# A change to a kernel

A Trainium2 kernel in Tile. Each change is traced through the code before it is run; then its result is given, and at the end why.

## The inputs

From the reference program:

~~~python
D_MODEL = 2048
BATCH = 1
SEQ = 512
DEPTH = 2
D_MIX = D_MODEL
CONV_W = D_MIX // 4
CONV_K = 3
SB_HEADS = 8
SB_HD = 128
SB_W = SB_HEADS * SB_HD
SB_BLOCK = 128
GLA_HEADS = 4
GLA_W = D_MIX - CONV_W - SB_W
GLA_DV = GLA_W // GLA_HEADS
GLA_DK = GLA_DV // 2
GLA_LR = 16
GLA_TAU = 16.0
GLA_CHUNK = 64
EPS = 1e-6
IN_SPLITS = (CONV_W,) * 4 + (SB_W,) * 4 + (GLA_HEADS * GLA_DK,) * 2 + (GLA_W,) * 2 + (GLA_LR,)
N_IN = sum(IN_SPLITS)
kernel_name = "hybrid_conv_stickbreak_gla_parallel"
_drawn_inputs = setup_inputs
def setup_inputs(seed: int = 0) -> dict:
    key = jax.random.key(seed)
    ks = jax.random.split(key, 12)
    f32 = jnp.float32
    n = lambda k, shape: jax.random.normal(k, shape, f32)
    x = n(ks[0], (BATCH, SEQ, D_MODEL))
    norm_g = 1.0 + 0.02 * n(ks[1], (DEPTH, D_MODEL))
    w_in = n(ks[2], (DEPTH, D_MODEL, N_IN)) * D_MODEL ** -0.5
    conv_w = n(ks[3], (DEPTH, CONV_K, CONV_W)) * CONV_K ** -0.5
    conv_b = 0.02 * n(ks[4], (DEPTH, CONV_W))
    sb_qn_g = 1.0 + 0.02 * n(ks[5], (DEPTH, SB_HD))
    sb_kn_g = 1.0 + 0.02 * n(ks[6], (DEPTH, SB_HD))
    gla_w_up = n(ks[7], (DEPTH, GLA_LR, GLA_HEADS * GLA_DK)) * GLA_LR ** -0.5
    gla_b_up = 0.02 * n(ks[8], (DEPTH, GLA_HEADS * GLA_DK))
    gla_on_g = 1.0 + 0.02 * n(ks[9], (DEPTH, GLA_DV))
    w_out = n(ks[10], (DEPTH, D_MIX, D_MODEL)) * (D_MIX ** -0.5) * 0.5
    return {"x": x, "norm_g": norm_g, "w_in": w_in, "conv_w": conv_w, "conv_b": conv_b,
            "sb_qn_g": sb_qn_g, "sb_kn_g": sb_kn_g, "gla_w_up": gla_w_up, "gla_b_up": gla_b_up,
            "gla_on_g": gla_on_g, "w_out": w_out}
def setup_inputs(seed=0):
    import zlib
    import numpy as np
    out = dict(_drawn_inputs(seed))
    spreads = {}
    factors = {'norm_g': 4.135,
     'conv_b': 26.472,
     'sb_qn_g': 35.278,
     'sb_kn_g': 35.661,
     'gla_b_up': 63.602,
     'gla_on_g': 64.0}
    for name, (base, spread) in spreads.items():
        noise = np.random.default_rng([zlib.crc32(name.encode()), seed]).standard_normal(out[name].shape)
        drawn = base * np.exp(spread * noise) if base else spread * noise
        out[name] = __import__('jax').numpy.asarray(drawn.astype(out[name].dtype))
    for name, factor in factors.items():
        out[name] = (out[name] * factor).astype(out[name].dtype)
    return out
~~~

## The kernel

This version passes the check below. Parts that the changes do not touch are left out, as marked.

~~~python
import concourse.bass as bass
import concourse.tile as tile
from concourse import bass_isa, mybir
from concourse._compat import with_exitstack
F32 = mybir.dt.float32
F16 = mybir.dt.float16
BF16 = mybir.dt.bfloat16
I32 = mybir.dt.int32
U8 = mybir.dt.uint8
AF = mybir.ActivationFunctionType
ALU = mybir.AluOpType
AX = mybir.AxisListType
LNEXP = "natural_log_exp_and_others"
PSUM = bass.MemoryType.PSUM
DRAM = bass.MemoryType.DRAM
P = 128
EPS = 1e-6
TAU = 16.0
XBITS = 8.0
RED = bass_isa.ReduceOp
CV_H, CV_B, CV_C, CV_G = 0, 512, 1024, 1536
SB_Q, SB_K, SB_V, SB_G = 2048, 3072, 4096, 5120
GL_Q, GL_K, GL_V, GL_G, GL_LR = 6144, 6400, 6656, 7168, 7680
QUICK = ((3, 4, 6), (3, 4, 5, 6))
CHUNKS = ((((3, 0), (2, 512)), (3, 2)), (((0, 0), (1, 128)), (0, 1)))
@with_exitstack
def hybrid_trunk(ctx, tc, x, norm_g, w_in, conv_w, conv_b, sb_qn_g, sb_kn_g,
                 gla_w_up, gla_b_up, gla_on_g, w_out, out):
    nc = tc.nc
    V, S, G, T = nc.vector, nc.scalar, nc.gpsimd, nc.tensor
    depth, D = norm_g.shape
    seq = x.shape[1]
    KT = D // P
    NT = seq // P
    HK = KT // 2
    GW = 256
    LR = 16
    GX = GW + LR
    NG = D // GW
    const = ctx.enter_context(tc.tile_pool(name="const", bufs=1))
    stage = ctx.enter_context(tc.tile_pool(name="stage", bufs=2))
    wpool = ctx.enter_context(tc.tile_pool(name="wpool", bufs=3))
    big = ctx.enter_context(tc.tile_pool(name="big", bufs=4))
    work = ctx.enter_context(tc.tile_pool(name="work", bufs=2))
    small = ctx.enter_context(tc.tile_pool(name="small", bufs=2))
    psp = ctx.enter_context(tc.tile_pool(name="psp", bufs=3, space=PSUM))
    psz = ctx.enter_context(tc.tile_pool(name="psz", bufs=2, space=PSUM))
    psm = ctx.enter_context(tc.tile_pool(name="psm", bufs=1, space=PSUM))
    dram = ctx.enter_context(tc.tile_pool(name="dram", bufs=1, space=DRAM))
    uid = [0]
    def nm(s):
        uid[0] += 1
        return f"{s}_{uid[0]}"
    def sm(n, tag, bufs=None):
        return small.tile([P, n], F32, tag=tag, name=nm(tag), bufs=bufs)
    def wk(shape, tag, bufs=None, dt=F32):
        return work.tile(shape, dt, tag=tag, name=nm(tag), bufs=bufs)
    def newbig(tag, shape, dt):
        return big.tile(shape, dt, tag="big", name=nm(tag))
    def bank(pool, tag):
        return pool.tile([P, 512], F32, tag=tag, name=nm("ps" + tag))
    def bank2():
        return psz.tile([P, 2, 512], F32, tag="z", name=nm("psz"))
    S.preload_act_table_set(LNEXP)
    xin = x.rearrange("b s d -> (b s) d")
    xs = dram.tile([seq, D], F32, tag="xs", name="xs")
    xt = [newbig("x", [P, 2, D], F32) for _ in range(2)]
    def xload(t):
        nc.sync.dma_start(xt[t // 2][:, t % 2, :], xin[t * P:(t + 1) * P, :])
    grow = wk([4, D // 4], "e")
    nc.sync.dma_start(grow, norm_g[0].rearrange("(r c) -> r c", r=4))
    ngr = const.tile([P, depth, KT], F32, tag="ngr", name="ngr")
    S.dma_start(ngr, norm_g.rearrange("l (p k) -> p l k", k=KT))
    xload(0)
    order = tc.manual_schedule(engines={mybir.EngineType.DVE, mybir.EngineType.Activation})
    order.__enter__()
    ones = const.tile([P, 1], F32, tag="ones", name="ones")
    V.memset(ones, 1.0)
    epst = const.tile([P, 1], F32, tag="epst", name="epst")
# ... lines 80 to 88 left out
    ident = const.tile([P, P], F32, tag="ident", name="ident")
    V.tensor_scalar(ident, colno, pno, None, ALU.is_equal)
    LEV = [64, 32, 16, 8, 4, 2, 1, 0]
    masks = const.tile([P, len(LEV), P], U8, tag="masks", name="masks")
    def make_masks():
        bits = wk([P, 2, P], "e", dt=I32)
        V.tensor_copy(bits[:, 0, :], colno)
        V.tensor_copy(bits[:, 1, :], pno.to_broadcast([P, P]))
        V.tensor_tensor(bits[:, 0, :], bits[:, 0, :], bits[:, 1, :], ALU.bitwise_xor)
        far = bits[:, 1, :].bitcast(F32)
        V.tensor_copy(far, bits[:, 0, :])
        V.tensor_scalar(bits[:, 1, :], bits[:, 1, :], 0x7F800000, None, ALU.bitwise_and)
        for li, h in enumerate(LEV):
            V.tensor_scalar(masks[:, li, :], far, float(h), None, ALU.is_equal)
    avg = const.tile([P, 1], F32, tag="avg", name="avg")
    G.memset(avg, 1.0 / P)
    HT = P // 2
    def gains(l):
        gb = [wk([P, D // 2], "g") for _ in range(2)]
        for h in range(2):
            S.dma_start(gb[h], norm_g[l, h * (D // 2):(h + 1) * (D // 2)].partition_broadcast(P))
        return gb
    NP = depth * (12 + 4 + 1 + 1 + 2 + 1)
# ... lines 112 to 126 left out
    par = const.tile([P, NP], F32, tag="par", name="par")
    def pcol(k, i):
        return par[:, base[k] + i:base[k] + i + 1]
    def allmax(src, n, tag):
        gm = sm(n, tag + "gm")
        G.partition_all_reduce(gm, src, P, RED.absmax)
        return gm
    def pow2(dst, m, lift, tag):
        c = sm(dst.shape[-1], tag + "pc")
        V.tensor_scalar(c, m, 2.0 ** -90, None, ALU.max)
        V.tensor_scalar(c.bitcast(I32), c.bitcast(I32), 0x7F800000, None, ALU.bitwise_and)
        V.tensor_scalar(dst, c, 2.0 ** lift, None, ALU.mult)
    def rsqrt(dst, src, scale, n, tag):
        r0 = sm(n, tag + "r0")
        S.activation(r0, src, AF.Ln, scale=scale, bias=epst)
        S.activation(r0, r0, AF.Exp, scale=-0.5)
        m = sm(n, tag + "rm")
        V.tensor_scalar(m, src, scale, EPS, ALU.mult, ALU.add)
        t = sm(n, tag + "rt")
        V.scalar_tensor_tensor(t, r0, -0.5, r0, ALU.mult, ALU.mult)
        V.tensor_tensor(t, t, m, ALU.mult)
        V.scalar_tensor_tensor(dst, t, 1.5, r0, ALU.add, ALU.mult)
    identb = const.tile([P, P], BF16, tag="identb", name="identb")
# ... lines 150 to 152 left out
    def gain_bits(i):
        S.activation(g3[:, i, :], grow, AF.Copy)
        if i < 2:
            V.tensor_tensor(grow, grow, g3[:, i, :], ALU.subtract)
    gps_ = [bank2(), bank2()]
    def spread(h):
        for a in range(2):
            r = 2 * h + a
            for i in range(3):
                T.matmul(gps_[h][:, a, :], identb[:4, r:r + 1].to_broadcast([4, P]), g3[:, i, :], start=i == 0,
                         stop=i == 2)
    def gain_copy(h):
        gb.append(wk([P, D // 2], "g"))
        S.activation(gb[h], gps_[h].rearrange("p a c -> p (a c)"), AF.Copy)
    xun = const.tile([P, depth], F32, tag="xun", name="xun")
    kg = const.tile([P, depth, P], F32, tag="kg", name="kg")
    zun = const.tile([P, depth], F32, tag="zun", name="zun")
    nzun = const.tile([P, depth], F32, tag="nzun", name="nzun")
    nbu = const.tile([P, depth, 2], F32, tag="nbu", name="nbu")
    onmax = const.tile([P, depth], F32, tag="onmax", name="onmax")
    gmx = sm(depth, "gmx")
    gain_bits(0)
    V.tensor_reduce(gmx, ngr, AX.X, ALU.max, apply_absolute_value=True)
# ... lines 176 to 186 left out
    xsc = const.tile([P, depth], F32, tag="xsc", name="xsc")
# ... lines 188 to 190 left out
    cmask = const.tile([P, P], BF16, tag="cmask", name="cmask")
    V.tensor_scalar(cmask, colno, pno, -1e30, ALU.is_ge, ALU.mult)
    after = const.tile([P, P], BF16, tag="after", name="after")
# ... lines 194 to 199 left out
            V.tensor_reduce(onmax[:, l:l + 1], pcol("on", l), AX.X, ALU.max, apply_absolute_value=True)
# ... lines 201 to 225 left out
        for gi in range(NG):
# ... lines 227 to 232 left out
    def load(i):
        with tc.high_priority():
            load_(i)
    staged, whole, peak, scales = {}, {}, {}, {}
    def junk(n):
        return wk([P, HK * GX], "junk", 1, dt=U8)[:, :n]
    def fetch(i):
        l, src, cols = specs[i]
        staged[i] = st = []
        whole[i] = stage.tile([P, KT, GX], F32, tag="st", name=nm("st"))
# ... lines 243 to 251 left out
    def wmax(i, h):
        n = sum(c[1] for c in specs[i][2])
        if h == 0:
            peak[i] = sm(2, "wm")
        S.activation(junk(HK * n).rearrange("p (k n) -> p k n", k=HK), staged[i][h][:, :, :n], AF.Square,
                     accum_out=peak[i][:, h:h + 1])
    def wscale(i):
# ... lines 259 to 276 left out
        u = sm(1, "wu", bufs=6)
        V.tensor_tensor(u, p2, mixun[l] if src is w_out else xun[:, l:l + 1], ALU.mult)
        loaded[i] = ([], u)
        scales[i] = sc
    def wpeak0(part):
        if part == 0:
            peak[0] = sm(3, "wm0")
        if part < 2:
            ks = slice(0, HK) if part == 0 else slice(HK // 2, HK)
            n = (ks.stop - ks.start) * GW
            S.activation(junk(n).rearrange("p (k n) -> p k n", n=GW), staged[0][part][:, ks, :GW], AF.Square,
                         accum_out=peak[0][:, part:part + 1])
        else:
            V.tensor_reduce(peak[0][:, 2:3], staged[0][1][:, :HK // 2, :GW], AX.XY, ALU.max,
                            apply_absolute_value=True)
    def whi0(h, q, eng):
        if q == 0:
            wh = wpool.tile([P, HK, GX], F16, tag="wh", name=nm("wh"))
            wl = wpool.tile([P, HK, GX], F16, tag="wl", name=nm("wl"))
            loaded[0][0].append((wh, wl))
        wh = loaded[0][0][h][0]
        ks = slice(q * (HK // 2), (q + 1) * (HK // 2))
        if eng is S:
            S.activation(wh[:, ks, :GW], staged[0][h][:, ks, :GW], AF.Copy, scale=scales[0])
        else:
            V.tensor_scalar(wh[:, ks, :GW], staged[0][h][:, ks, :GW], scales[0], None, ALU.mult)
    lasthi = {}
    def whi(i, h):
        n = sum(c[1] for c in specs[i][2])
        wh = wpool.tile([P, HK, GX], F16, tag="wh", name=nm("wh"))
        wl = wpool.tile([P, HK, GX], F16, tag="wl", name=nm("wl"))
        lasthi[i] = S.activation(wh[:, :, :n], staged[i][h][:, :, :n], AF.Copy, scale=scales[i])
        loaded[i][0].append((wh, wl))
    def wlo(i, h):
        n = sum(c[1] for c in specs[i][2])
        wh, wl = loaded[i][0][h]
        V.scalar_tensor_tensor(wl[:, :, :n], staged[i][h][:, :, :n], scales[i], wh[:, :, :n], ALU.mult, ALU.subtract)
    def load_(i):
        with tc.issue_after(lasthi[i - 1].ins):
            for h in range(2):
                wmax(i, h)
        wscale(i)
        if i in quick:
            wsums(i)
            return
        for h in range(2):
            whi(i, h)
            wlo(i, h)
    def wsums(i):
        sc = scales[i]
        b11, b12, b21, b22 = (whole[i][:, r::2, c * P:(c + 1) * P] for r in range(2) for c in range(2))
        room = []
        def split(b):
            if not room:
                if len(loaded[i][0]) < 6:
                    a = [wpool.tile([P, HK, GX], F16, tag=t, name=nm(t)).rearrange("p k c -> p (k c)")
                         for t in ("wh", "wl")]
                    room.extend([p_[:, n * HK * P:(n + 1) * HK * P] for p_ in a] for n in range(2))
                else:
                    room.append([wk([P, HK * P], t, dt=F16) for t in ("e", "ga")])
            h_, l_ = (a.rearrange("p (k c) -> p k c", c=P) for a in room.pop(0))
            hi = S.activation(h_, b, AF.Copy, scale=sc)
            V.scalar_tensor_tensor(l_, b, sc, h_, ALU.mult, ALU.subtract)
            loaded[i][0].append((h_, l_))
            return hi
        split(b11)
        split(b22)
        V.tensor_tensor(b22, b12, b22, ALU.add)
        V.tensor_tensor(b12, b11, b12, ALU.add)
        V.tensor_tensor(b11, b11, b22, ALU.add)
        split(b11)
        lasthi[i] = split(b22)
        split(b21)
        split(b12)
        V.tensor_tensor(b21, b11, b21, ALU.add)
        split(b21)
    def weights():
        i = cursor[0]
        cursor[0] += 1
        if i + 2 < len(specs):
            with tc.high_priority():
                fetch(i + 2)
        if i and i + 1 < len(specs):
            load(i + 1)
        return loaded.pop(i)
    fetch(0)
    for t in range(1, NT):
        xload(t)
    fetch(1)
    for dst, ap in rows:
        nc.sync.dma_start(dst, ap)
    ssq = sm(NT * NG, "ssq").rearrange("p (t g) -> p t g", g=NG)
    xscale = {}
    def xnorm(l, t):
        tot = ssq[:, t, 0:1]
        if l:
            tot = sm(1, "xtot")
            V.tensor_reduce(tot, ssq[:, t, :], AX.X, ALU.add)
        rstd = sm(1, "xrstd")
        rsqrt(rstd, tot, 1.0 / D, 1, "x")
        rs_ = sm(1, "xrs")
        V.tensor_tensor(rs_, rstd, xsc[:, l:l + 1], ALU.mult)
        xscale[t] = rs_
    def xgain(t, h):
        xv = xt[t // 2][:, t % 2, h * (D // 2):(h + 1) * (D // 2)]
        V.scalar_tensor_tensor(xv, xv, xscale[t], gb[h], ALU.mult, ALU.mult)
    xps = {}
    def xhigh(t, h, dst):
        xv = xt[t // 2][:, t % 2, :]
        xps[t, h] = ps = bank2().rearrange("p a (k c) -> p (a k) c", c=P)
        for i in range(HK):
            k = h * HK + i
            T.matmul(ps[:, i, :], xv[:, k * P:(k + 1) * P], ident, start=i % 4 == 0, stop=True, is_transpose=True,
                     skip_group_check=True)
        S.activation(dst[0][:, t, h * HK:(h + 1) * HK, :], ps, AF.Copy)
    def xlow(t, h, dst, on_pe):
        ps = xps.pop((t, h))
        xh, xl = (a[:, t, h * HK:(h + 1) * HK, :] for a in dst)
        if not on_pe:
            V.tensor_tensor(xl, ps, xh, ALU.subtract)
            return
        for i in range(0, HK, 4):
            T.matmul(ps[:, i:i + 4, :], negi, xh[:, i:i + 4, :], start=False, stop=True, skip_group_check=True)
        S.activation(xl, ps, AF.Copy)
    def xprep(l, t, dst):
        xnorm(l, t)
        for h in range(2):
            xgain(t, h)
            if t >= NT // 2:
                xhigh(t, h, dst)
                xlow(t, h, dst, False)
                continue
            xv = xt[t // 2][:, t % 2, h * (D // 2):(h + 1) * (D // 2)]
            parts = wk([P, 2, D // 2], *((("raw", 1), ("qp", 1))[h] if t else ("th", 2)), F16)
            S.activation(parts[:, 0], xv, AF.Copy)
            V.tensor_tensor(parts[:, 1], xv, parts[:, 0], ALU.subtract)
            for i in range(2):
                nc.sync.dma_start_transpose(dst[i][:, t, h * HK:(h + 1) * HK, :], parts[:, i])
    def halves(tag):
        return [newbig(tag, [P, NT, KT, P], F16) for _ in range(2)]
    mix = halves("x")
    def xsquare(t):
        S.activation(junk(D), xt[t // 2][:, t % 2, :], AF.Square, accum_out=ssq[:, t, 0:1])
# ... lines 420 to 445 left out
    xsquare(2)
    xlow(1, 0, mix, False)
    xlow(1, 1, mix, False)
    xnorm(0, 2)
    xgain(2, 0)
# ... lines 451 to 457 left out
    xgain(3, 1)
    xlow(2, 0, mix, False)
    xlow(2, 1, mix, False)
    wmax(1, 1)
    wscale(1)
    xhigh(3, 0, mix)
    xhigh(3, 1, mix)
    whi(1, 0)
    xlow(3, 0, mix, False)
    xlow(3, 1, mix, False)
    wlo(1, 0)
    whi(1, 1)
    wlo(1, 1)
    make_masks()
    order.__exit__(None, None, None)
    for l in range(depth):
        last = l == depth - 1
        xh, xl = mix
        def project_cols():
            w, u = weights()
            ps = [bank(psp, "p") for _ in range(2)]
            for h in range(2):
                wh, wl = w[h]
                for c, o in enumerate(ps):
                    cs = slice(c * P, (c + 1) * P)
                    for kk in range(HK):
                        k = h * HK + kk
                        st_ = (h == 0 and kk == 0)
                        en = (h == 1 and kk == HK - 1)
                        T.matmul(o, wh[:, kk, cs], xh[:, :, k, :], start=st_, stop=False)
                        T.matmul(o, wh[:, kk, cs], xl[:, :, k, :], start=False, stop=False)
                        T.matmul(o, wl[:, kk, cs], xh[:, :, k, :], start=False, stop=en)
            return ps, u
        def tok_mm(o, ah, al, w, t, k, n, st_, en):
            wh, wl = w[k // HK]
            kk = k % HK
            T.matmul(o, ah[:, t, k, :], wh[:, kk, :n], start=st_, stop=False, skip_group_check=True)
            T.matmul(o, ah[:, t, k, :], wl[:, kk, :n], start=False, stop=False, skip_group_check=True)
            T.matmul(o, al[:, t, k, :], wh[:, kk, :n], start=False, stop=en, skip_group_check=True)
        def project_toks(ah, al, late=()):
            w, u = weights()
            ps = [bank(psp, "p") for _ in range(2)]
            rounds = [[k for k in range(h * HK, (h + 1) * HK) if k not in late] for h in range(2)] + [list(late)]
            lastk = [q for q in rounds if q][-1][-1]
            for ks in rounds:
                for t in range(NT):
                    o = ps[t // 2][:, (t % 2) * GW:(t % 2 + 1) * GW]
                    for k in ks:
                        tok_mm(o, ah, al, w, t, k, GW, k == 0 and t % 2 == 0, k == lastk)
            return ps, u
        def msums():
            parts = [[wk([P, 2, HK, P], tag, bufs, F16) for _ in range(2)] for tag, bufs in
                     (("zw", None), ("v", None), ("th", 2))]
            parts.append([wk([P, 2, HK, P], tag, 1, F16) for tag in ("raw", "qp")])
            if last:
                room = [newbig("x", [P, 4, HK, P], F32)[:, n] for _ in range(2) for n in range(3)]
            for t in range(2):
                (h11, h12), (h21, h22), (l11, l12), (l21, l22) = (
                    (a[:, q, 0::2, :], a[:, q, 1::2, :]) for a in mix for q in (t, t + 2))
                def put(n, a):
                    hi, lo = (p_[:, t] for p_ in parts[n])
                    S.activation(hi, a, AF.Copy)
                    V.tensor_tensor(lo, a, hi, ALU.subtract)
                if last:
                    e, g, f = room[3 * t:3 * t + 3]
                else:
                    e, g, f = (wk([P, HK, P], tag) for tag in ("g", "g", "kT"))
                V.tensor_tensor(e, h21, h22, ALU.subtract)
                V.tensor_tensor(f, l21, l22, ALU.subtract)
                V.tensor_tensor(e, e, f, ALU.add)
                V.tensor_tensor(g, h11, e, ALU.subtract)
                V.tensor_tensor(g, g, l11, ALU.add)
                put(0, g)
                put(1, e)
                V.tensor_tensor(e, h12, g, ALU.subtract)
                V.tensor_tensor(e, e, l12, ALU.add)
                put(2, e)
                V.tensor_tensor(g, g, h22, ALU.subtract)
                V.tensor_tensor(g, g, l22, ALU.subtract)
                put(3, g)
            return parts
        def project_quick(sums):
            (w11, w22, wT2, wT3, w21, wt1, wT4), u = weights()
            (pa, pd), (pb, pf) = ([bk[:, n * GW:(n + 1) * GW] for n in range(2)]
                                  for bk in [bank(psp, "p") for _ in range(2)])
            a11, a12, a22 = ([a[:, 2 * r:2 * r + 2, c::2, :] for a in mix] for r, c in ((0, 0), (0, 1), (1, 1)))
            s_, a21_22, a12_s, a11_21 = sums
            def prod(o, w, a, start, stop=False):
                for t in range(2):
                    for kk in range(HK):
                        for i, (p_, q_) in enumerate(((0, 0), (0, 1), (1, 0))):
                            T.matmul(o[:, t * P:(t + 1) * P], a[p_][:, t, kk, :], w[q_][:, kk, :],
                                     start=start and t == kk == i == 0, stop=stop and kk == HK - 1 and i == 2,
                                     skip_group_check=True)
            def half(a, r, c):
                return y[:, 2 * r:2 * r + 2, c * P:(c + 1) * P], a.rearrange("p (t c) -> p t c", c=P)
            y = wk([P, NT, GW], "g")
            tmp = wk([P, 4, GW], "g")
            p1, v_, d7, u_ = (tmp[:, n, :] for n in range(4))
            prod(pa, w11, a11, True)
            S.activation(p1, pa, AF.Copy)
            prod(pf, w22, a12_s, True)
            prod(pb, wT2, s_, False)
            V.tensor_tensor(v_, pb, p1, ALU.subtract)
            prod(pd, wT3, a11_21, False)
            S.activation(d7, pd, AF.Copy)
            prod(pa, w21, a12, False)
            o, a = half(pa, 0, 0)
            S.activation(o, a, AF.Copy)
            prod(pb, wt1, a21_22, False, True)
            V.tensor_tensor(u_, pb, p1, ALU.subtract)
            o, a = half(pf, 0, 1)
            V.tensor_tensor(o, a, half(u_, 0, 1)[1], ALU.add)
            o, a = half(u_, 1, 1)
            V.tensor_tensor(o, a, half(d7, 1, 1)[1], ALU.subtract)
            yield 0, y[:, :2, :].rearrange("p a c -> p (a c)"), u
            prod(pd, wT4, a22, False, True)
            o, a = half(pd, 1, 0)
            V.tensor_tensor(o, a, half(v_, 1, 0)[1], ALU.subtract)
            yield 2, y[:, 2:, :].rearrange("p a c -> p (a c)"), u
        def project_by_token(ah, al, n):
            w, u = weights()
            ps = []
            for t in range(NT):
                o = bank(psp, "p")
                for i, (a_, part) in enumerate(((ah, 0), (al, 0), (ah, 1))):
                    for k in range(KT):
                        T.matmul(o[:, :n], a_[:, t, k, :], w[k // HK][part][:, k % HK, :n],
                                 start=i == 0 and k == 0, stop=i == 2 and k == KT - 1)
                ps.append(o)
                yield t, o, u
        def gate(ps, u, mx=None):
            g = wk([P, 2, seq], "g")
            for c in range(2):
                y = g[:, c, :]
                S.activation(y, ps[c], AF.Copy, scale=u)
                a = wk([P, seq], "ga")
                S.activation(a, y, AF.Abs)
                S.activation(a, a, AF.Exp, scale=-1.0)
                S.activation(a, a, AF.Ln, bias=1.0)
                V.scalar_tensor_tensor(a, y, 0.0, a, ALU.min, ALU.subtract)
                S.activation(a, a, AF.Exp)
                V.tensor_tensor(y, y, a, ALU.mult)
            if mx is not None:
                V.tensor_reduce(mx, g, AX.XY, ALU.max, apply_absolute_value=True)
            return g
        mix = halves("m")
        mh, ml = mix
        spare = [[mh[:, t, 4:12, :].rearrange("p k c -> p (k c)")[:, n * seq:(n + 1) * seq] for n in range(2)]
                 for t in range(NT)]
        src16, tgt16 = spare[:2], [[a.rearrange("p (t h c) -> p t h c", t=NT, h=2) for a in b] for b in spare[2:]]
        att16 = [ml[:, t, 4:12, :].rearrange("p k c -> p (k c)").rearrange("p (t h c) -> p t h c", t=NT, h=2)
                 for t in range(2)]
        for a in mh, ml:
            G.memset(a[:, :, 4:12, :], 0.0)
        pmix = sm(8, "pmix")
        split, common = set(), []
        def mixscale(j, m, tag, top=11.0):
            pow2(pmix[:, j:j + 1], m, -top, tag)
            s_ = sm(1, tag + "smix")
            V.reciprocal(s_, pmix[:, j:j + 1])
            return s_
        def mixsplit(k, y, s_, t0=0):
            y3 = y.rearrange("p (t c) -> p t c", c=P)
            ts_ = slice(t0, t0 + y3.shape[1])
            s_ = common[0] if common else s_
            split.add(k)
            S.activation(mh[:, ts_, k, :], y3, AF.Copy, scale=s_)
            V.scalar_tensor_tensor(ml[:, ts_, k, :], y3, s_, mh[:, ts_, k, :], ALU.mult, ALU.subtract)
        gv = [wk([P, 2, NT, GW], "v", dt=F16) for _ in range(2)]
        gu = sm(2, "gu")
        def split_v(v, t, o):
            S.activation(v[:, 0, t, :], o, AF.Copy, scale=2.0 ** -14)
            V.scalar_tensor_tensor(v[:, 1, t, :], o, 2.0 ** -14, v[:, 0, t, :], ALU.mult, ALU.subtract)
        for t, o, u in project_by_token(xh, xl, GW):
# ... lines 633 to 692 left out
        for p in range(2):
# ... lines 694 to 698 left out
            gsc.append(mixscale(6 + p, m, "g"))
        def split_src(e, dst, b):
            hi, lo = (dst(a) for a in src16[b])
            S.activation(hi, e, AF.Copy)
            V.tensor_tensor(lo, e, hi, ALU.subtract)
        def split_tgt(e, b):
            for hh in range(2):
                hs = slice(hh * HT, (hh + 1) * HT)
                eh = e[hs].rearrange("p (g c) -> p g c", c=HT)
                hi, lo = (a[hs, :, hh, :] for a in tgt16[b])
                S.activation(hi, eh, AF.Copy)
                V.tensor_tensor(lo, eh, hi, ALU.subtract)
        def mm3(o, sb, ss, tb, g0, g1):
            for i, (a, b) in enumerate(((0, 0), (0, 1), (1, 0))):
                T.matmul(o, src16[sb][a][:, ss], tgt16[tb][b][:, g0:g1].rearrange("p g h c -> p (g h c)"),
                         start=i == 0, stop=i == 2)
        tsl = [slice(t * P, (t + 1) * P) for t in range(NT)]
        for p in range(2):
# ... lines 717 to 722 left out
                def sides(a):
                    a4 = a.rearrange("p (b s j) -> p b s j", s=2, j=h)
                    return a4[:, :, 0, :], a4[:, :, 1, :]
# ... lines 726 to 759 left out
            for two, bias in ((0, (nT[:, p, 0:1], None, nT[:, p, 2:3], None)),
# ... lines 761 to 763 left out
                for t in range(NT):
                    tgt = int(t >= 2 if two else t % 2)
                    et = e[:, tgt, n[tgt] * P:(n[tgt] + 1) * P]
                    n[tgt] += 1
                    S.activation(et, Pp[:, tsl[t]], AF.Exp, scale=(-1.0 if tgt else 1.0) / TAU,
                                 bias=bias[t] if bias[t] is not None else 0.0)
                    V.scalar_tensor_tensor(et, et, 1.0, (q_ if tgt else k_)[:, tsl[t]], ALU.min, ALU.mult)
                split_src(e[:, 0, :], lambda a: a[:, :256], two)
                split_tgt(e[:, 1, :], two)
            for i in range(NT):
                S.activation(att16[0][:, i], attd[:, i], AF.Copy, scale=2.0 ** -21)
                V.scalar_tensor_tensor(att16[1][:, i], attd[:, i], 2.0 ** -21, att16[0][:, i], ALU.mult, ALU.subtract)
            ax = [wk([P, 2, 512], tag, dt=F16) for tag in ("za", "za", "e")]
# ... lines 777 to 782 left out
            for a, o in zip(ax, (aps[:, 0], aps[:, 1], aps2[:, 0])):
                S.activation(a[:, 0], o, AF.Copy, scale=2.0 ** -21)
                V.scalar_tensor_tensor(a[:, 1], o, 2.0 ** -21, a[:, 0], ALU.mult, ALU.subtract)
            ops2 = bank2()
            for hh in range(2):
                ops_ = ops2[:, hh, :]
                seqmm = [(tsl[t], t, [a[:, t, hh, :] for a in att16]) for t in range(NT)]
                for t, cs, a, g0, g1 in ((0, tsl[1], ax[0], 0, 2), (2, tsl[3], ax[0], 2, 4),
                                         (0, slice(256, 512), ax[1], 0, 4), (1, slice(256, 512), ax[2], 0, 4)):
                    seqmm.append((cs, t, [a[:, i].rearrange("p (g h c) -> p g h c", h=2, c=HT)[:, g0:g1, hh, :]
                                          for i in range(2)]))
                for i, (cs, t, a) in enumerate(seqmm):
                    for n, (vi, ai) in enumerate(((0, 0), (0, 1), (1, 0))):
                        T.matmul(ops_[:, cs], gv[p][:, vi, t, hh * P:(hh + 1) * P], a[ai], start=i == n == 0,
                                 stop=i == len(seqmm) - 1 and n == 2, skip_group_check=True)
            for hh in range(2):
                ops_ = ops2[:, hh, :]
# ... lines 800 to 803 left out
                ms = bank(psm, "m")
                T.matmul(ms, avg.to_broadcast([P, P]), sq, start=True, stop=True)
                r_ = wk([P, seq], "e")
                S.activation(r_, ms, AF.Ln, bias=epst)
                S.activation(r_, r_, AF.Exp, scale=-0.5)
                V.tensor_tensor(sq, r_, r_, ALU.mult)
                V.scalar_tensor_tensor(sq, ms, EPS, sq, ALU.add, ALU.mult)
                V.tensor_scalar(sq, sq, -0.5, 1.5, ALU.mult, ALU.add)
                V.tensor_tensor(r_, r_, sq, ALU.mult)
                V.tensor_tensor(o_, o_, r_, ALU.mult)
                V.scalar_tensor_tensor(o_, o_, pcol("on", l), gg[p][:, hh, :], ALU.mult, ALU.mult)
                mixsplit(12 + 2 * p + hh, o_, gsc[p])
        def weight_ratio():
            pmx = allmax(pmix, 8, "r")
            V.tensor_reduce(pmx[:, 0:1], pmx, AX.X, ALU.max)
            mixun[l] = pmx[:, 0:1]
            rp = sm(1, "rpm")
            V.reciprocal(rp, mixun[l])
            rt_ = sm(8, "ratio")
            V.tensor_scalar(rt_, pmix, rp, None, ALU.mult)
            for j in [j for j in range(8) if 2 * j in split]:
                ks = slice(2 * j, 2 * j + 1 + (2 * j + 1 in split))
                for m in mh, ml:
                    V.tensor_scalar(m[:, :, ks, :], m[:, :, ks, :], rt_[:, j:j + 1], None, ALU.mult)
            common.append(rp)
        def conv_in(j, then=lambda: None):
            ps, u = project_cols()
            hb = wk([P, 2, seq], "qT")
            for c in range(2):
                S.activation(hb[:, c, :], ps[c], AF.Copy, scale=u)
            then()
            ps, u = project_cols()
            uc = wk([P, 2, seq], "raw", 1) if j else wk([P, 2, seq], "zw")
            for c in range(2):
                V.scalar_tensor_tensor(uc[:, c, :], ps[c], u, hb[:, c, :], ALU.mult, ALU.mult)
            y = wk([P, 2, seq], "kT")
            for c in range(2):
                ch = 2 * j + c
                def w_(i):
                    return pcol("cw", (l * 3 + i) * 4 + ch)
                V.tensor_scalar(y[:, c, :], uc[:, c, :], w_(2), pcol("cb", l * 4 + ch), ALU.mult, ALU.add)
                for d in (1, 2):
                    V.scalar_tensor_tensor(y[:, c, d:], uc[:, c, :seq - d], w_(2 - d), y[:, c, d:], ALU.mult, ALU.add)
            then()
            return y
        def conv_out(j, y, then=lambda: None):
# ... lines 850 to 853 left out
            def limit(m):
                V.tensor_reduce(m, y, AX.XY, ALU.max, apply_absolute_value=True)
                return m
            then()
            if j:
                V.tensor_scalar(bound[:, 1:2], limit(bound[:, 0:1]), loaded[cursor[0]][1], 2.0 ** 29, ALU.mult, ALU.mult)
                s_ = mixscale(j, bound[:, 1:2], "c", 12.0)
                weight_ratio()
            ps, u = project_cols()
            for c in range(2):
                V.scalar_tensor_tensor(y[:, c, :], ps[c], u, y[:, c, :], ALU.mult, ALU.mult)
            if not j:
                s_ = mixscale(j, limit(bound[:, 0:1]), "c")
            for c in range(2):
                mixsplit(2 * j + c, y[:, c, :], s_)
        conv_out(0, conv_in(0))
        later = []
        def go():
            if later:
                later.pop(0)()
        def attend(j, qT, kT, vh, vl, vu, g, s_):
            th = [None, None]
            def scores(hh):
                th[hh] = wk([P, 2, 10, P], "th", 2, F16)
                for n, (qtiles, _) in enumerate(CHUNKS):
                    zw = sum((t + 1) * P for t, _ in qtiles)
                    z = bank2().rearrange("p a c -> p (a c)")
                    for t, o in qtiles:
                        for i, (a_, b_) in enumerate(((0, 0), (0, 1), (1, 0))):
                            T.matmul(z[:, o:o + (t + 1) * P], qT[:, a_, t, hh, :], kT[:, b_, :t + 1, hh, :],
                                     start=i == 0 and o % 512 == 0, stop=i == 2, skip_group_check=True)
                    a = wk([P, 896], "za")
                    parts = a.bitcast(F16)
                    a = a[:, :zw]
                    zs = zun[:, l:l + 1]
                    S.activation(a, z[:, :zw], AF.Abs, scale=zs)
                    S.activation(a, a, AF.Exp, scale=-1.0)
                    S.activation(a, a, AF.Ln, bias=1.0)
                    w = wk([P, zw], "zw")
                    S.activation(w, z[:, :zw], AF.Relu, scale=nzun[:, l:l + 1])
                    V.scalar_tensor_tensor(w, w, -1.0, a, ALU.mult, ALU.subtract)
                    V.scalar_tensor_tensor(a, z[:, :zw], zs, w, ALU.mult, ALU.subtract)
# ... lines 896 to 910 left out
            def values(hh):
# ... lines 912 to 927 left out
                for n, (_, cols) in enumerate(CHUNKS):
                    q0 = min(cols)
                    a = op[:, 2 * n:2 * n + 2, :]
                    V.scalar_tensor_tensor(y[:, q0:q0 + 2, :], a[:, ::-1, :] if cols[0] > cols[1] else a, vu[:, 1:2],
                                           g[:, hh, q0 * P:(q0 + 2) * P].rearrange("p (t c) -> p t c", c=P),
                                           ALU.mult, ALU.mult)
                mixsplit(4 + 2 * j + hh, y.rearrange("p t c -> p (t c)"), s_)
            later.extend((lambda: scores(0), lambda: scores(1), lambda: values(0), lambda: values(1)))
        for j in range(4):
            bm = sm(2, "bm")
            ps, u = project_toks(xh, xl)
            vhl = wk([P, 2, NT, GW], "v", dt=F16)
            vh, vl = vhl[:, 0], vhl[:, 1]
            for b in range(2):
                bs = slice(2 * b, 2 * b + 2)
                v3 = ps[b].rearrange("p (a c) -> p a c", a=2)
                S.activation(vh[:, bs, :], v3, AF.Copy, scale=2.0 ** -14)
                V.scalar_tensor_tensor(vl[:, bs, :], v3, 2.0 ** -14, vh[:, bs, :], ALU.mult, ALU.subtract)
            V.tensor_reduce(bm[:, 0:1], vh, AX.XY, ALU.max, apply_absolute_value=True)
            vu = sm(2, "vu")
            V.tensor_scalar(vu[:, 0:1], u, 2.0 ** 14, None, ALU.mult)
# ... lines 949 to 954 left out
            V.scalar_tensor_tensor(m, gm, vu[:, 0:1], bm[:, 1:2], ALU.mult, ALU.mult)
            s_ = mixscale(2 + j, m, "b")
            go()
            qkT = []
            for gain in (None, kg[:, l, :]):
                ps, u = project_toks(xh, xl)
                sq = sm(8, "qs")
                raw = wk([P, NT, GW], "raw", 1)
                for b in range(2):
                    rb = raw[:, 2 * b:2 * b + 2, :]
                    S.activation(rb, ps[b].rearrange("p (a c) -> p a c", a=2), AF.Copy)
                    e = wk([P, 2 * GW], "e")
                    S.activation(e, rb.rearrange("p a c -> p (a c)"), AF.Square)
# ... lines 968 to 973 left out
                if gain is None:
                    r8 = raw.rearrange("p a (h c) -> p (a h) c", c=P)
                    V.tensor_tensor(r8, r8, rs.rearrange("p (a o) -> p a o", o=1).to_broadcast([P, 8, P]), ALU.mult)
                else:
                    for t in range(NT):
                        for hh in range(2):
                            rp = raw[:, t, hh * P:(hh + 1) * P]
                            V.scalar_tensor_tensor(rp, rp, rs[:, 2 * t + hh:2 * t + hh + 1], gain, ALU.mult, ALU.mult)
                top = 2.0 ** 10 if gain is None else 1.0
                parts = wk([P, 2, NT * GW], "qp", 1, F16)
                S.activation(parts[:, 0], raw.rearrange("p t c -> p (t c)"), AF.Copy, scale=top)
                V.scalar_tensor_tensor(parts[:, 1], raw.rearrange("p t c -> p (t c)"), top, parts[:, 0],
                                       ALU.mult, ALU.subtract)
                nT_ = wk([P, 2, NT, 2, P], "kT" if qkT else "qT", dt=F16)
                for i in range(2):
                    nc.sync.dma_start_transpose(nT_[:, i].rearrange("p t h c -> p (t h) c"), parts[:, i])
                qkT.append(nT_)
                go()
            attend(j, *qkT, vh, vl, vu, g, s_)
        conv_out(1, conv_in(1, go), go)
        while later:
            go()
        if not last:
            xt = [newbig("x", [P, 2, D], F32) for _ in range(2)]
            ssq = sm(NT * NG, "ssq").rearrange("p (t g) -> p t g", g=NG)
        res_src = xin if l == 0 else xs
        def finish(gi, t, n, ps, u, rt, ot):
            cs = slice(gi * GW, (gi + 1) * GW)
            dst = ot[:, t:t + n, :] if last else xt[t // 2][:, t % 2:t % 2 + n, cs]
            V.scalar_tensor_tensor(dst, ps.rearrange("p (a c) -> p a c", c=GW)[:, :n, :], u, rt[:, t:t + n, :],
                                   ALU.mult, ALU.add)
            to = out[0] if last else xs
            nc.sync.dma_start(to[t * P:(t + n) * P, cs].rearrange("(t p) c -> p t c", p=P), dst)
            if not last:
                for i in range(n):
                    S.activation(junk(GW), dst[:, i, :], AF.Square, accum_out=ssq[:, t + i, gi:gi + 1])
        for gi in range(NG):
            rt = wk([P, NT, GW], "qT")
            S.dma_start(rt, res_src[:, gi * GW:(gi + 1) * GW].rearrange("(t p) c -> p t c", p=P))
            ot = wk([P, NT, GW], "kT") if last else None
            if gi == 1:
                sums = msums()
            if gi in QUICK[l]:
                for t, o, u in project_quick(sums):
                    finish(gi, t, 2, o, u, rt, ot)
                if gi == max(QUICK[l]) and not last:
                    gb = gains(l + 1)
            elif gi == NG - 1:
                for t, o, u in project_by_token(mh, ml, GW):
                    finish(gi, t, 1, o[:, :GW], u, rt, ot)
                    if not last:
                        with tc.high_priority():
                            xprep(l + 1, t, mix)
            else:
                ps, u = project_toks(mh, ml, (11, 2, 3) if gi < 2 else ())
                for b in range(2):
                    finish(gi, 2 * b, 2, ps[b], u, rt, ot)
_INS = ["x", "norm_g", "w_in", "conv_w", "conv_b", "sb_qn_g", "sb_kn_g",
        "gla_w_up", "gla_b_up", "gla_on_g", "w_out"]
_OUTS = [((1, 512, 2048), "float32")]
def kernel(**inputs):
    import numpy as _np
    import concourse.bacc as _bacc
    import concourse.tile as _tile
    from concourse import mybir as _mybir
    from concourse.bass_utils import run_bass_kernel_spmd as _run
    nc = _bacc.Bacc("TRN2", target_bir_lowering=False, num_devices=1)
    arrays, args = {}, []
    for name in _INS:
        a = _np.ascontiguousarray(inputs[name])
        arrays[f"in_{name}_dram"] = a
        args.append(nc.dram_tensor(f"in_{name}_dram", a.shape, _mybir.dt.from_np(a.dtype), kind="ExternalInput").ap())
    for i, (shape, dtype) in enumerate(_OUTS):
        dt = _mybir.dt.from_np(_np.dtype(dtype))
        args.append(nc.dram_tensor(f"out_{i}_dram", shape, dt, kind="ExternalOutput").ap())
    with _tile.TileContext(nc, schedule_with_timeline_sim=True) as tc:
        hybrid_trunk(tc, *args)
    r = _run(nc, [arrays], core_ids=[0])
    got = tuple(r.results[0][f"out_{i}_dram"] for i in range(len(_OUTS)))
    return got[0]
~~~

## The check

Each version is built for the chip and then run in the instruction-level simulator with its race detector on. The run must end, and the outputs must be finite and agree with the reference within bounds. A version can fail by a data race, a semaphore race, a deadlock, NaN or inf, wrong values, a read of memory that it has not written, or a refusal by the build. The simulator fills memory that was never written with NaN and refuses most reads of bytes that still belong to an earlier tile. Tile gives a tile its slot at its first write; tiles of one tag take their slots in the order in which the code first writes them, while other ready work may be reordered; a deadlock over slots is found when the kernel is built. The race detector takes semaphore waits and drains, with what follows from them, as order. Queue order serves between TensorE's matmuls and transposes, except in the row-tile case below; on another engine it does not order a compute instruction's write after an earlier compute instruction's read, whatever the distance. It also counts as data races, when nothing orders them, two engines on one PSUM bank and 32-partition quadrant, reads included; two matmuls from different row tiles of one tiling mode into one bank and quadrant; and two Pool instructions in which different Q7 cores both read or both write the same 16 partitions, the cores being counted from each operand's start partition. A wait on an engine's compute instruction covers its earlier compute instructions. Most reads of SBUF or PSUM bytes last written under another tensor's name are refused, padding included.

## Change 1, to the kernel above

~~~diff
--- before.py
+++ after.py
@@ -22,6 +22,7 @@
 SB_Q, SB_K, SB_V, SB_G = 2048, 3072, 4096, 5120
 GL_Q, GL_K, GL_V, GL_G, GL_LR = 6144, 6400, 6656, 7168, 7680
 QUICK = ((3, 4, 6), (3, 4, 5, 6))
+AHEAD = (99, 99, 99)
 CHUNKS = ((((3, 0), (2, 512)), (3, 2)), (((0, 0), (1, 128)), (0, 1)))
 @with_exitstack
 def hybrid_trunk(ctx, tc, x, norm_g, w_in, conv_w, conv_b, sb_qn_g, sb_kn_g,
@@ -340,16 +341,16 @@
             loaded[i][0].append((h_, l_))
             return hi
         split(b11)
+        V.tensor_tensor(b11, b11, b12, ALU.add)
+        V.tensor_tensor(b12, b12, b22, ALU.add)
+        split(b12)
+        V.tensor_tensor(b12, b11, b22, ALU.add)
+        split(b12)
+        lasthi[i] = split(b22)
+        V.tensor_tensor(b22, b12, b21, ALU.add)
+        split(b21)
+        split(b11)
         split(b22)
-        V.tensor_tensor(b22, b12, b22, ALU.add)
-        V.tensor_tensor(b12, b11, b12, ALU.add)
-        V.tensor_tensor(b11, b11, b22, ALU.add)
-        split(b11)
-        lasthi[i] = split(b22)
-        split(b21)
-        split(b12)
-        V.tensor_tensor(b21, b11, b21, ALU.add)
-        split(b21)
     def weights():
         i = cursor[0]
         cursor[0] += 1
@@ -509,6 +510,8 @@
             parts = [[wk([P, 2, HK, P], tag, bufs, F16) for _ in range(2)] for tag, bufs in
                      (("zw", None), ("v", None), ("th", 2))]
             parts.append([wk([P, 2, HK, P], tag, 1, F16) for tag in ("raw", "qp")])
+            def do(f, *a):
+                steps.append(f(*a))
             if last:
                 room = [newbig("x", [P, 4, HK, P], F32)[:, n] for _ in range(2) for n in range(3)]
             for t in range(2):
@@ -517,27 +520,26 @@
                 def put(n, a):
                     hi, lo = (p_[:, t] for p_ in parts[n])
                     S.activation(hi, a, AF.Copy)
-                    V.tensor_tensor(lo, a, hi, ALU.subtract)
+                    do(V.tensor_tensor, lo, a, hi, ALU.subtract)
                 if last:
                     e, g, f = room[3 * t:3 * t + 3]
                 else:
                     e, g, f = (wk([P, HK, P], tag) for tag in ("g", "g", "kT"))
-                V.tensor_tensor(e, h21, h22, ALU.subtract)
-                V.tensor_tensor(f, l21, l22, ALU.subtract)
-                V.tensor_tensor(e, e, f, ALU.add)
-                V.tensor_tensor(g, h11, e, ALU.subtract)
-                V.tensor_tensor(g, g, l11, ALU.add)
+                do(V.tensor_tensor, f, h22, l22, ALU.add)
+                do(V.tensor_tensor, e, h21, f, ALU.subtract)
+                do(V.tensor_tensor, e, e, l21, ALU.add)
+                do(V.tensor_tensor, g, h11, e, ALU.subtract)
+                do(V.tensor_tensor, g, g, l11, ALU.add)
                 put(0, g)
+                do(V.tensor_tensor, f, g, f, ALU.subtract)
+                put(3, f)
                 put(1, e)
-                V.tensor_tensor(e, h12, g, ALU.subtract)
-                V.tensor_tensor(e, e, l12, ALU.add)
+                do(V.tensor_tensor, e, h12, g, ALU.subtract)
+                do(V.tensor_tensor, e, e, l12, ALU.add)
                 put(2, e)
-                V.tensor_tensor(g, g, h22, ALU.subtract)
-                V.tensor_tensor(g, g, l22, ALU.subtract)
-                put(3, g)
             return parts
         def project_quick(sums):
-            (w11, w22, wT2, wT3, w21, wt1, wT4), u = weights()
+            (w11, wT3, wT2, w22, w21, wt1, wT4), u = weights()
             (pa, pd), (pb, pf) = ([bk[:, n * GW:(n + 1) * GW] for n in range(2)]
                                   for bk in [bank(psp, "p") for _ in range(2)])
             a11, a12, a22 = ([a[:, 2 * r:2 * r + 2, c::2, :] for a in mix] for r, c in ((0, 0), (0, 1), (1, 1)))
@@ -556,11 +558,11 @@
             p1, v_, d7, u_ = (tmp[:, n, :] for n in range(4))
             prod(pa, w11, a11, True)
             S.activation(p1, pa, AF.Copy)
-            prod(pf, w22, a12_s, True)
-            prod(pb, wT2, s_, False)
-            V.tensor_tensor(v_, pb, p1, ALU.subtract)
             prod(pd, wT3, a11_21, False)
             S.activation(d7, pd, AF.Copy)
+            prod(pb, wT2, s_, True)
+            V.tensor_tensor(v_, pb, p1, ALU.subtract)
+            prod(pf, w22, a12_s, False)
             prod(pa, w21, a12, False)
             o, a = half(pa, 0, 0)
             S.activation(o, a, AF.Copy)
@@ -823,8 +825,8 @@
             V.tensor_scalar(rt_, pmix, rp, None, ALU.mult)
             for j in [j for j in range(8) if 2 * j in split]:
                 ks = slice(2 * j, 2 * j + 1 + (2 * j + 1 in split))
-                for m in mh, ml:
-                    V.tensor_scalar(m[:, :, ks, :], m[:, :, ks, :], rt_[:, j:j + 1], None, ALU.mult)
+                S.activation(mh[:, :, ks, :], mh[:, :, ks, :], AF.Copy, scale=rt_[:, j:j + 1])
+                V.tensor_scalar(ml[:, :, ks, :], ml[:, :, ks, :], rt_[:, j:j + 1], None, ALU.mult)
             common.append(rp)
         def conv_in(j, then=lambda: None):
             ps, u = project_cols()
@@ -997,11 +999,16 @@
             xt = [newbig("x", [P, 2, D], F32) for _ in range(2)]
             ssq = sm(NT * NG, "ssq").rearrange("p (t g) -> p t g", g=NG)
         res_src = xin if l == 0 else xs
+        steps, out_ = [], {}
+        def order(a, b):
+            tc.add_manual_dep(a.ins, b.ins.name, mybir.DependencyInfo(
+                mybir.DependencyClass.NoSync, mybir.DependencyReason.DATA), reason="order")
         def finish(gi, t, n, ps, u, rt, ot):
             cs = slice(gi * GW, (gi + 1) * GW)
             dst = ot[:, t:t + n, :] if last else xt[t // 2][:, t % 2:t % 2 + n, cs]
-            V.scalar_tensor_tensor(dst, ps.rearrange("p (a c) -> p a c", c=GW)[:, :n, :], u, rt[:, t:t + n, :],
-                                   ALU.mult, ALU.add)
+            out_.setdefault(gi, []).append(
+                V.scalar_tensor_tensor(dst, ps.rearrange("p (a c) -> p a c", c=GW)[:, :n, :], u, rt[:, t:t + n, :],
+                                       ALU.mult, ALU.add))
             to = out[0] if last else xs
             nc.sync.dma_start(to[t * P:(t + n) * P, cs].rearrange("(t p) c -> p t c", p=P), dst)
             if not last:
@@ -1013,6 +1020,12 @@
             ot = wk([P, NT, GW], "kT") if last else None
             if gi == 1:
                 sums = msums()
+                for a in steps[AHEAD[0]:]:
+                    order(a, out_[0][1])
+            if gi == 2:
+                for n in range(2):
+                    for a in steps[AHEAD[1 + n]:]:
+                        order(a, out_[1][n])
             if gi in QUICK[l]:
                 for t, o, u in project_quick(sums):
                     finish(gi, t, 2, o, u, rt, ot)
@@ -1025,7 +1038,7 @@
                         with tc.high_priority():
                             xprep(l + 1, t, mix)
             else:
-                ps, u = project_toks(mh, ml, (11, 2, 3) if gi < 2 else ())
+                ps, u = project_toks(mh, ml, (11, 2, 3) if not gi else ())
                 for b in range(2):
                     finish(gi, 2 * b, 2, ps[b], u, rt, ot)
 _INS = ["x", "norm_g", "w_in", "conv_w", "conv_b", "sb_qn_g", "sb_kn_g",
~~~

### Trace

1. Hunks in order.
 - `AHEAD = (99, 99, 99)`: a new module constant.
 - `wsums`: order of the in-place sums on `b11..b22` (views of `whole[i]`, tag "st") and of the seven `split` calls (tags "wh"/"wl", then "e"/"ga").
 - `msums`: `do` appends V instructions to `steps`; the sums in `e`, `g`, `f` are re-derived; `put(3, …)` comes second and takes `f`.
 - `project_quick`: new unpack order; `pd` moves up, and `start=True` moves from `pf` to `pb`.
 - `weight_ratio`: rescaling of `mh` moves from V to S.
 - Outer loop: `steps`, `out_`, a function `order`, and `finish` recording its V instruction.
 - `gi` loop: dependency loops over `steps[AHEAD…:]`.
 - Late k order (11, 2, 3) only at `gi == 0`.

2. Weight sums, by hand. `split(b11)` stores w11. Then b11 = b11+b12 (t1). b12 = b12+b22, stored second as T3. b12 = t1+b22 = b11+b12+b22, stored third as T2. `lasthi[i] = split(b22)` stores the untouched b22 fourth. b22 = T2+b21 is T4. b21 is stored fifth, t1 sixth, T4 seventh. The unpack `(w11, wT3, wT2, w22, w21, wt1, wT4)` agrees position by position. Is an original overwritten before use? b12 is last needed in raw form by the T3 sum, b22 by `split(b22)`, and b21 by both the T4 sum and `split(b21)`; it is never overwritten. No.

3. In-place writes against earlier readers: b12 is rewritten as T2 after S read T3 for `h_` and V read it for `l_`. All are views of one tile, and Tile tracks WAR by access history and emits the waits. The values converted to fp16 are the same seven expressions as before, so the scale that `wscale` (partly left out) picks covers the same magnitudes.

4. Slots of "wh"/"wl", 3 buffers. `len(loaded[i][0])` at each empty `room` is 0, 2, 4, 6, so three pool pairs are taken and the seventh uses "e"/"ga". Pair 1 is (w11, T3), consumed by products 1 and 2; pair 2 is (T2, w22), consumed by 3 and 4; pair 3 is (w21, t1), by 5 and 6; T4 by 7. Before, the pairs were likewise consumed at 1-2, 3-4, 5-6, 7. For `gi=4` following `gi=3`, pair 1 waits for products 1 and 2 of the earlier call, which depend on nothing in the later load. No cycle appears. `lasthi` stays the fourth S split, so the edge for the next `wmax` sits at the same depth.

5. Activation sums. f = h22+l22 = a22. e = h21-f+l21 = a21-a22. g = h11-e+l11 = a11-a21+a22, put as 0. f = g-f = a11-a21, put as 3. e is put as 1, then e = h12-g+l12 = a12-s, put as 2. The names `s_, a21_22, a12_s, a11_21` index 0..3, so each fits.

6. Is anything read unwritten? f is written by the first V instruction before `e` uses it; e and g are written whole before being read; for the last layer they are disjoint slices `room[3*t:3*t+3]` of the big tiles (tile 0 for t=0, tile 1 for t=1). Shapes are [P, 8, 128], F32 and F16 operands mixed, all at partition 0, legal for V.

7. Slot order in `msums`. In layer 0, `f` (tag "kT", two buffers) now lives until `put(3, f)` finishes; t=0 and t=1 fill the two slots, and no other "kT" tile is written until layer 1. The two "g" tiles of t=1 wait for those of t=0, as their last readers belong to t=0 only. "raw" and "qp" are single-buffered and are now first written before "v" and "th"; their earlier holders are the attention and convolution tiles, read by instructions emitted earlier and not depending on the sums. The reorder across different tags creates no circular wait.

8. PSUM. Bank A holds pa (columns 0–255) and pd (256–511); bank B holds pb and pf. `start=start and t == kk == i == 0` flags just one matmul. In bank A that is pa's first; pd then finds its bits clear and overwrites. In bank B it is now pb's first with T2, which clears the bank; pb's t=1 columns and later pf find clear bits and overwrite. Is pf issued after that start? It is in code order, and bank-level dependencies within a tile keep two TensorE accesses in queue order. The Trainium skill's PSUM page states the rule of one `first_mm` per bank and quadrant with disjoint columns, and that is kept here. Had pf retained True as well, pb's later accumulation would have broken; the changed `False` closes that.

9. Output algebra. v = s·T2 − a11·b11. u = pb after t1 minus p1 = s·T2 + (a21−a22)·t1 − a11·b11 = a11·b12 + s·b22. C12 = (a12−s)·b22 + u = a12·b22 + a11·b12. d7 = (a11−a21)(b12+b22), so u−d7 = a21·b12 + a22·b22. C21 = d7 + a22·T4 − v = a21·b11 + a22·b21. C11 = a11·b11 + a12·b21. All four come out right; d7 is copied before T4 is added to pd.

10. Cross-engine use of the banks: V reads pb for `v_` while pf would write the same bank; S reads pd for `d7` while pa is written later in bank A. Tile's bank overlap tracking serializes two engines on one bank. `v_` waits only for pb and `tmp`, so pf waiting on it cannot loop back.

11. `weight_ratio`. `rt_[:, j:j+1]` is an F32 [P,1] pointer scale, the form already used with Copy elsewhere (`scale=u`). The Trainium skill's ScalarE page gives `func(scale*in+bias)` with per-partition pointers. Ratios are quotients of powers of two, so mh and ml scale alike, as before. The access pattern is the one V used. Later readers (msums and TensorE) get Tile's waits on S.

12. Names. `order` first holds the manual schedule; `order.__exit__` runs before the loop rebinds it. `steps` is bound before `msums()` runs at gi=1. Steps number 12 per t, 24 in all, so `steps[99:]` is empty and no manual edge is added; `out_[0][1]` is not evaluated.

13. Late order at gi=1: `rounds` becomes 0..7, 8..15, []; `lastk` is 15 and k=0 comes first, the shape that gi=2 already has. In each bank, t even starts and t odd relies on clear bits.

14. Weighing: no fault was found in the printed lines. `wscale` and parts of `values` are left out and unchanged. The riskiest new access is pf written without `start` in bank B; the line `prod(pb, wT2, s_, True)` ahead of it closes it. The remaining risk is a scheduling or slot surprise at the build. The forecast is a pass.

Verdict before the run: it passes the check (chance of passing: 89 in 100).

### Result

The version deadlocked.

~~~text
DeadlockException: Deadlock detected!
Tile x_1919_17453 (needed by I-17461, InstTensorTensor from kernel.py::514) is waiting for a slot of tag 'big' of pool 'big' (bufs=4); all of that tag's slots are held by m_1099_10112, m_1100_10113, x_1918_17452, x_1920_17454.
Tile wh_1971_17983 (needed by I-17985, InstActivation from kernel.py::339) is waiting for a slot of tag 'wh' of pool 'wpool' (bufs=3); all of that tag's slots are held by wh_1950_17737, wh_1952_17746, wh_1954_17753.
Tile qT_2006_18761 (needed by I-18762, InstDMACopy from kernel.py::1019) is waiting for a slot of tag 'qT' of pool 'work' (bufs=2); all of that tag's slots are held by qT_1960_17961, qT_1983_18361.
Tile st_1985_18364 (needed by I-18365, InstDMACopy from kernel.py::248) is waiting for a slot of tag 'st' of pool 'stage' (bufs=2); all of that tag's slots are held by st_1941_17718, st_1962_17964.
If the tiles on a line above must be live at the same time, raise bufs= for their tag or give some of them another tag.
  line 1062, in kernel: with _tile.TileContext(nc, schedule_with_timeline_sim=True) as tc:
~~~

## Trying a fix

The first line says that, in the last layer, `x_1919_17453` waits for a `big` slot. Two of four are held by the current `mix` (`m_1099`, `m_1100`), two by `x_1918` and `x_1920`. In `room`, `newbig` stands inside both `for` clauses, so it makes six tiles, each used for one slice, not two tiles of three. For t=0, `e`, `g`, `f` are 1918, 1919, 1920. Formerly `f` died at `e + f`, before `g` was first written. The change's `do(V.tensor_tensor, f, g, f, ALU.subtract)` keeps `f` alive past that write while `e` is needed too: three live tiles, two slots. The `wh`, `qT` and `st` lines are waits behind it. The repair can put the three buffers of each `t` in one slot; calling `newbig` twice does, and keeps the new sums.

~~~diff
--- before.py
+++ after.py
@@ -514,5 +514,5 @@
                 steps.append(f(*a))
             if last:
-                room = [newbig("x", [P, 4, HK, P], F32)[:, n] for _ in range(2) for n in range(3)]
+                room = [b[:, n] for b in [newbig("x", [P, 4, HK, P], F32) for _ in range(2)] for n in range(3)]
             for t in range(2):
                 (h11, h12), (h21, h22), (l11, l12), (l21, l22) = (
~~~

Two tiles plus the two of `mix` make four, the count of `big`. Each is 4 * 8 * 128 * 4 bytes, 16 KiB per partition, the size the tag already has, so space does not grow. The slots come free once the last layer's projections are done with `xh` and `xl`, which need nothing from the sums. The slices are disjoint and written before they are read. The risk left is a later slot cycle in the quick products; the algebra recounts correctly. Chance of passing: 91 in 100.

The patched version passed the check.

The run confirms that six one-slice tiles starved `big`: with two tiles of three slices, the build ends and the outputs agree, though the patched version was not run on a chip. The one hunk was tested alone. It cures the fault, adds no ordering edge and keeps every line of the new sums. It gives up only the separate release of each temporary's slot, which no later `big` tile needs.

## Why change 1 failed

A slot is taken at a tile's first write and freed only after its last access. The first half is Tile's stated rule; the second is Tile's release, which depends on all accessors. The kernel before the change made the same six tiles, but `V.tensor_tensor(e, e, f, ALU.add)` ended the life of `f` before `g` was written, so at most two were live at once.

On a chip. The build stops while the instructions are being ordered, so no program exists and nothing reaches a chip.

The trace in hindsight. Step 6 is wrong: it calls the temporaries "disjoint slices `room[3*t:3*t+3]` of the big tiles (tile 0 for t=0, tile 1 for t=1)". It assumed that the outer `for` of the comprehension made one tile per trip. The element expression, `newbig` included, runs on all 2 × 3 = 6 trips, so `room[0:3]` is three tiles.

Step 7 weighed slots for "kT", "g", "raw" and "qp" and never visited tag "big". It noticed that `f` now lives until `put(3, f)`, but only in layer 0, and did not carry that over to the last layer. Its sentence that the reorder "across different tags creates no circular wait" holds, as the patched version keeps that order; the shortage lay within one tag.

Step 14 therefore ranked a PSUM write as the riskiest access. The sums and output algebra of steps 2, 5 and 9, and the 12 steps per t in step 12, recount correctly.

To carry over. When a reorder lengthens a temporary's life, count the tiles of its tag live at once in every branch that supplies it, and count the calls of an allocator in a comprehension's element expression as the product of the trips of all its loops.
